# A change to a kernel

A Trainium2 kernel in raw Bass. Each change is traced through the code before it is run; then its result is given, and at the end why.

## The inputs

From the reference program:

~~~python
D_MODEL = 1024
BATCH = 1
SEQ = 512
DEPTH = 2
HEAD_DIM = 64
A_Q_HEADS = 8
A_KV_HEADS = 2
WINDOW = 128
ROPE_DIM = HEAD_DIM // 4
ROPE_THETA = 500000.0
B_HEADS = 4
B_DK = 64
B_DV = 64
C_HEADS = 4
C_DK = 64
C_DV = 64
CONV_WIDTH = 4
CHUNK = 64
D_FF = -(-8 * D_MODEL // (3 * 256)) * 256
D_MIX = A_Q_HEADS * HEAD_DIM + B_HEADS * B_DV + C_HEADS * C_DV
C_CONV_CH = C_HEADS * (2 * C_DK + C_DV)
IN_SIZES = (A_Q_HEADS * HEAD_DIM, A_KV_HEADS * HEAD_DIM, A_KV_HEADS * HEAD_DIM,
            B_HEADS * B_DK, B_HEADS * B_DK, B_HEADS * B_DV, B_HEADS * B_DV,
            C_CONV_CH, C_HEADS * C_DV, C_HEADS, C_HEADS)
D_IN = sum(IN_SIZES)
NORM_EPS = 1e-6
GRID_W = 64
CTX_LEN = 256
A_HEADS = 8
A_HEAD_DIM = 64
ROPE_THETA_2 = 10000.0
Q_BLOCK = 128
B_HEAD_DIM = 128
B_CHUNK = 128
B_CONV = 3
POOL_WINDOWS = (2, 4, 8, 16)
POOL_GROUP = D_MODEL // 4
N_EXPERTS = 16
EC_FACTOR = 2
D_EXPERT = 1024
A_Q = A_HEADS * A_HEAD_DIM
A_KV = A_KV_HEADS * A_HEAD_DIM
def setup_inputs(seed=0):
    out = dict(first_inputs(seed))
    for name, value in second_inputs(seed + 1).items():
        if name != "x":
            out[name + "_2"] = value
    return out
def setup_inputs(seed=0):
    import zlib
    import numpy as np
    out = dict(_drawn_inputs(seed))
    spreads = {}
    factors = {'attn_q_norm': 8.0,
     'attn_k_norm': 8.0,
     'attn_sinks': 8.0,
     'hgrn_out_norm': 5.556,
     'gdn_out_norm': 7.043,
     'ctx_2': 3.091,
     'g_norm1_2': 8.0,
     'g_norm2_2': 6.673,
     'g_qnorm_2': 8.0,
     'g_knorm_2': 8.0,
     'g_hnorm_2': 8.0,
     'g_final_2': 2.965}
    for name, (base, spread) in spreads.items():
        noise = np.random.default_rng([zlib.crc32(name.encode()), seed]).standard_normal(out[name].shape)
        drawn = base * np.exp(spread * noise) if base else spread * noise
        out[name] = __import__('jax').numpy.asarray(drawn.astype(out[name].dtype))
    for name, factor in factors.items():
        out[name] = (out[name] * factor).astype(out[name].dtype)
    return out
~~~

## The kernel

This version passes the check below. Parts that the changes do not touch are left out, as marked.

~~~python
from contextlib import ExitStack
import numpy as np
import concourse.bass as bass
from concourse import mybir
ALU = mybir.AluOpType
ACT = mybir.ActivationFunctionType
F32 = mybir.dt.float32
I32 = mybir.dt.int32
F32R = mybir.dt.float32r
AX = mybir.AxisListType
P = 128
D = 1024
KB = D // P
T = 512
NT = T // P
TC = 256
# ... lines 17 to 19 left out
E = 16
CAP = 2 * T // E
EPS = 1e-6
# ... lines 23 to 37 left out
PAD = 8
# ... lines 39 to 44 stand in the diff
    c = {}
# ... lines 46 to 74 left out
    first = {}
# ... lines 76 to 86 left out
    where = np.where((d < 32)[:, None], (t // 64)[None, :], (t % 64)[None, :]).astype(np.float32)
# ... lines 88 to 92 left out
    for w in POOLS:
        lo, hi = w // 2, w - 1 - w // 2
# ... lines 95 to 98 left out
    at, n = {}, 0
    for name, a in tables.items():
        at[name] = (n, n + a.shape[1])
# ... lines 102 to 141 left out
        self.weights, self.layer, self.v, self.cond, self.to = weights, layer, v, cond, to
        self.bias = f"ada_b{layer}" if weights == "ada_w" else f"b_mod{layer}"
# ... lines 144 to 159 left out
SIGNALS = {
# ... lines 161 to 170 left out
    "sq": "ScalarE: squares of a block", "sq_sum": "TensorE: the sums of squares so far",
    "rstd": "ScalarE: reciprocal root of the mean square", "xn": "VectorE: a normalised block",
# ... lines 173 to 179 stand in the diff
    "vt": "TensorE: v by tokens", "vt_sb": "ScalarE: in SBUF",
    "score": "TensorE: a head's scores", "smax": "VectorE: masked, and their maxima", "pexp": "ScalarE: exponentials",
# ... lines 182 to 226 left out
    "e_gate": "TensorE: a pair's gates", "e_up": "TensorE: its ups", "e_exp": "ScalarE: silu(gate)",
    "e_act": "VectorE: silu(gate) up", "aT": "TensorE: turned", "aT_sb": "ScalarE: in SBUF",
# ... lines 229 to 234 stand in the diff
    "m_gates": "g_gates", "m_tok": "b_v", "m_b": "b_kdT", "m_wT": "g_t", "r_tok": "g_v",
    "r_affT": "g_cum", "r_thr_rows": "g_k", "half_used": "g_k", "x_sel": "g_vn",
    "r_raw_sb": "vt_sb", "r_turned": "b_score", "m_rows": "b_score", "m_ds": "b_ds", "m_qk": "g_r", "w_att": "g_r", "m_inter": "g_brows", "m_num": "g_score",
    "m_w": "g_rhs", "lo": "g_rhs", "m_kw": "g_al",
}
def build(nc, args, out, par):
    a = args
    general, first_t, even_t, pool_t = (packed(t)[1] for t in constants())
    with ExitStack() as ctx:
# ... lines 244 to 246 left out
        def place(into, suffix, dtype):
            return {name: into.enter_context(nc.sbuf_tensor(name + suffix, [P, n], dtype)) for name, n in sizes.items()}
# ... lines 249 to 252 left out
        x, h, mix = (plain[n].rearrange("p (k t) -> p k t", k=KB) for n in ("x", "h", "mix"))
        proj_all, work, small = (plain[n] for n in ("proj", "work", "small"))
        proj = proj_all[:, :].rearrange("p (k t) -> p k t", k=23)
        ps = ctx.enter_context(nc.psum_tensor("ps", [P, 8, 512], F32))
# ... lines 257 to 263 left out
        def param(name, k=None):
            lo, hi = par[name]
            return params[:, lo:hi] if k is None else params[:, lo + k:lo + k + 1]
        def cut(buffer, start, size, **shape):
            v = buffer[:, start:start + size]
            if not shape:
                return v
            names_ = " ".join(shape)
            return v.rearrange(f"p ({names_}) -> p {names_}", **shape)
        cond = cut(small, 0, 8 * 8, v=8, k=8)
        mod = cut(small, 64, 96, w=2, v=6, k=8)
# ... lines 275 to 281 left out
        ones, ident, halves = const("ones"), const("ident"), const("halves")
        def two(buffer, at):
            return cut(buffer, at, 2 * T, b=2, t=T)
        def four(buffer, at):
            return cut(buffer, at, 4 * T, h=4, t=T)
        hbuf = h.rearrange("p k t -> p (k t)")
# ... lines 288 to 294 stand in the diff
        vtok, w_tok = cut(hbuf, 3072, 512, n=4, f=P), cut(work, 0, 2048, n=4, f=T)
        positions = work[:, 7168:7680].bitcast(I32)
# ... lines 297 to 303 left out
        b_vt, b_kdt = cut(work, 3072, 1024, c=4, f=256), cut(work, 4096, 1024, c=4, f=256)
        b_s, b_tmp = cut(work, 5120, 256, b=2, e=P), cut(work, 5376, 256, b=2, e=P)
# ... lines 306 to 312 stand in the diff
        g_s = cut(work, 7168, 256, b=2, e=P)
        g_rhs, g_vnew, g_stmp = work[:, 7424:7680], work[:, 6144:6400], cut(work, 6400, 256, b=2, e=P)
# ... lines 315 to 323 left out
        def ctx_proj(i):
# ... lines 325 to 328 left out
            at = even_t["mask_b"][1] + {0: 0, 8: 1, 9: 2}[i] * TC
# ... lines 330 to 336 left out
        m_wt_raw, m_kw, m_tmp = (cut(proj_all, 1024 * i, 1024, i=8, t=P) for i in range(3))
# ... lines 338 to 345 left out
        r_pg, x_sel, e_act = work[:, 6144:7168], cut(work, 4096, 1024, k=KB, c=P), work[:, 5120:6144]
        r_pgT, y_store = cut(hbuf, 0, 4096, i=8, t=T), cut(proj_all, 0, 8192, i=8, d=D)
# ... lines 348 to 356 stand in the diff
        def by_rows(w, rows_, half):
# ... lines 358 to 369 left out
        for l in range(2):
            for blocks in PROJ_PANELS:
# ... lines 372 to 378 stand in the diff
            for half in range(2):
# ... lines 380 to 388 left out
        for s, blocks in enumerate(EVEN_PANELS):
            if s in (2, 3):
                modulation_panels(PLANS["even"][s:s + 1])
            lo, hi = blocks[0] * P, min(blocks[-1] * P + P, 2832)
# ... lines 393 to 399 stand in the diff
        panels.append((a["w_pool_grp"][0].rearrange("g (k p) e -> p (g k) e", p=P), KB, 256))
        expert_panels(1)
        def slot(n):
            _, k, width = panels[n]
            return cut(ring, n % RING * PANEL, k * width, k=k, n=width)
# ... lines 405 to 411 stand in the diff
            at = {0: 4096, 1: 4608, 2: 0, 3: 512, 20: 3072, 21: 3584}[k]
            return work[:, at:at + T]
        def even_block(s):
            n, at, width = even_blocks[s]
            return slot(n)[:, :, at:at + width], block_hi[s % 2][:, :, 0:width]
        down_panels = 2 * (-(-FB // 4))
        def rounded(v):
            return bass.AP(tensor=halves_of[v.tensor.name], offset=v.offset, ap=v.ap)
# ... lines 420 to 425 left out
            def link(ins):
                count[0] += 1
                ins.then_inc(sem[name], 1)
                eng.wait_ge(sem[name], count[0])
            return link
        block = ctx.enter_context(nc.Block())
        @block.sync
        def _(sp):
            for n, (src, k, width) in enumerate(panels):
                if n >= RING:
                    sp.wait_ge(sem["panel_used"], n - RING + 1)
                sp.dma_start(slot(n), src).then_inc(slot_in[n % RING], 16)
# ... lines 438 to 440 left out
        def _(pe):
            due = Due(sem)
            at, free, splits = [0], [0], [0]
            def mm(o, lhsT, rhs, start, stop, signal=None, **kw):
                i = pe.matmul(o, lhsT, rhs, start=start, stop=stop, **kw)
                if signal:
                    i.then_inc(sem[signal], 1)
                elif free[0]:
                    i.then_inc(sem["panel_used"], free[0])
                    free[0] = 0
            def mm3(o, lhs, rhs, start, stop, signal=None, used=None):
                mm(o, rounded(lhs[0]), rounded(rhs[0]), start, False)
                mm(o, rounded(lhs[0]), rounded(rhs[1]), False, False, used)
                mm(o, rounded(lhs[1]), rounded(rhs[0]), False, stop, signal)
            def turn(o, i, signal=None, n=P):
                t = pe.transpose(o, i, ident[0:n, 0:n])
                if signal:
                    t.then_inc(sem[signal], 1)
            def panel():
                n = at[0]
                at[0] += 1
                pe.wait_ge(slot_in[n % RING], 16 * (n // RING + 1))
                return slot(n)
            def halved_panel():
                w = panel()
                pe.wait_ge(*due("lo"))
                splits[0] += 1
                return panel_high(splits[0] - 1), w
# ... lines 469 to 486 left out
            def mod_columns(i):
                pe.wait_ge(*due("mod_sb"))
                if i >= 2:
                    pe.wait_ge(*due("mod_ready"))
# ... lines 491 to 493 left out
            def norm(of=sq, bank=4):
                t = of.shape[2]
                for k in range(KB):
                    pe.wait_ge(*due("sq"))
                    mm(ps[:, bank, 0:t], ones, of[:, k % of.shape[1], :], k == 0, k == KB - 1, "sq_sum")
            def late_vector(plan, i):
                if i >= 2:
                    pe.wait_ge(*due("mod_ready"))
# ... lines 502 to 516 left out
            def project_halved(blocks, rhs, tail=0, signal="lin", used="proj"):
                width_ = blocks + (tail > 0)
                for m in range(width_):
                    width = P if m < blocks else tail
                    if m % 2 == 0:
                        if m:
                            free[0] += 1
                        w = halved_panel()
                    if m >= 4:
                        pe.wait_ge(*due(used))
                    s = slice(m % 2 * P, m % 2 * P + width)
                    for k in range(KB):
# ... lines 529 to 536 stand in the diff
                def sums(n):
                    pe.wait_ge(*due("gn_sq"))
                    mm(ps[:, 4 + n % 2, :], halves, in_sq[:, n % 2, :], True, True, "gn_sum")
                def rotate(b):
                    pe.wait_ge(*due("gn"))
# ... lines 542 to 545 left out
                for i, b in enumerate(PROJ_ORDER):
                    width = P if b < 22 else 8
# ... lines 548 to 555 left out
                    for k in range(KB):
                        if i == 0:
                            pe.wait_ge(*due("lo"))
# ... lines 559 to 566 left out
                free[0] += 1
# ... lines 568 to 578 stand in the diff
                    pe.wait_ge(*due("mod_ready"))
                for j in (first, first + 1):
                    w = panel()
                    for k in (2 * j, 2 * j + 1):
                        for g in range(4):
                            mm(ps[32 * g:32 * g + 32, bank, 0:256], creps[vec.cond][:, k, :],
                               w[:, k % 2, g * 256:g * 256 + 256],
                               k == 0, k == KB - 1, "mod_row" if k == KB - 1 and g == 3 else None)
                    free[0] += 1
            def mod_turn(i, bank):
                pe.wait_ge(*due("mod_sb"))
                for j in range(2):
                    turn(ps[:, bank, 256 + j * P:384 + j * P], mod_rows[:, i % 2, j * P:j * P + P], "mod_tr" if j else None)
            def windows(l):
# ... lines 593 to 616 left out
                def output(hd):
                    pe.wait_ge(*due("probT_sb"))
                    if hd == 0:
                        pe.wait_ge(*due("mod_ready"))
# ... lines 621 to 690 left out
            def delta(l):
# ... lines 692 to 697 stand in the diff
                for hd in range(H1):
# ... lines 699 to 703 left out
                for hd in range(H1):
                    for c in range(NT):
                        mm(ps[:, hd, c * P:c * P + P], g_beta[:, hd * 4 + c:hd * 4 + c + 1].to_broadcast([P, P]),
# ... lines 707 to 712 stand in the diff
                    for hd in range(H1):
                        r = slice(hd % 2 * 64, hd % 2 * 64 + 64)
# ... lines 715 to 717 left out
                        for c in range(NT):
# ... lines 719 to 733 stand in the diff
                    for half in range(2):
                        pe.wait_ge(*due("g_al"))
                        for hd in (2 * half, 2 * half + 1):
                            for c in range(NT):
# ... lines 738 to 743 stand in the diff
                        for hd in (2 * half, 2 * half + 1):
                            if half:
                                pe.wait_ge(*due("g_yt"))
                            for c in range(NT):
                                cs = slice(c * P, c * P + P)
                                mm(ps[:, 4 + hd % 2, cs], g_X[:, hd, cs], g_Y[:, hd, cs], True, True,
# ... lines 750 to 756 stand in the diff
                                for c in range(NT):
                                    cs = slice(c * P, c * P + P)
# ... lines 759 to 763 left out
                for c in range(NT):
# ... lines 765 to 768 left out
                    pe.wait_ge(*due("g_rhs"))
# ... lines 770 to 782 left out
            def swiglu():
                for jj in range(FB // 2):
                    if jj >= 2:
                        pe.wait_ge(*due("ff", 2))
                    for s in range(2):
                        w = halved_panel()
                        for j in range(2):
                            for k in range(KB):
                                if jj == s == j == 0:
                                    pe.wait_ge(*due("lo"))
# ... lines 793 to 796 left out
                for half in range(2):
                    if half:
                        pe.wait_ge(*due("ff", 2))
                    for k0 in range(0, FB, 4):
                        w = halved_panel()
                        for k in range(k0, min(k0 + 4, FB)):
                            if half == 0:
                                pe.wait_ge(*due("lo"))
# ... lines 805 to 810 left out
            def barrier():
                pe.drain().then_inc(sem["stage"], 1)
                pe.wait_ge(*due("stage", 3))
            def project_even():
                plan = PLANS["even"]
                n_c, w, held = 0, None, False
                def sums(n):
                    t = T if n < 5 else TC
                    pe.wait_ge(*due("gn_sq"))
                    mm(ps[:, 6, 0:t], halves, e_in_sq[:, n % 2, 0:t], True, True, "gn_sum")
                def rotate(b):
                    pe.wait_ge(*due("gn"))
# ... lines 823 to 825 left out
                for i, b in enumerate(EVEN_ORDER):
# ... lines 827 to 833 left out
                    pe.wait_ge(*due("lo", 6 if i == 0 else 1 + KB if i == 2 else 1))
# ... lines 835 to 990 left out
            def experts(l):
# ... lines 992 to 1071 left out
                if plan:
                    pe.wait_ge(*due("mod_ready", 2))
# ... lines 1074 to 1110 left out
            def layer(l):
# ... lines 1112 to 1115 left out
                windows(l)
# ... lines 1117 to 1129 stand in the diff
                swiglu()
# ... lines 1131 to 1148 left out
            def even_layer():
# ... lines 1150 to 1156 left out
                attention()
# ... lines 1158 to 1164 stand in the diff
                due("h", KB)
                project_halved(8, (mix, h))
# ... lines 1167 to 1175 left out
        def _(act):
# ... lines 1177 to 1182 left out
            def to(signal, ins):
                ins.then_inc(sem[signal], 1)
            def barrier():
                act.drain().then_inc(sem["stage"], 1)
                act.wait_ge(*due("stage", 3))
            splits = [0]
            def split_panel():
                n = halved[splits[0]]
# ... lines 1191 to 1205 stand in the diff
                to("cond_exp", i)
# ... lines 1207 to 1211 left out
            def split_block(s):
                src, hi = even_block(s)
# ... lines 1214 to 1220 left out
            def norm(x_, h_, scale, shift, hi=None):
# ... lines 1222 to 1231 left out
                for k in range(KB):
                    act.wait_ge(*due("xn"))
                    to("h", f(h_[:, k, :], h_[:, k, :], ACT.Identity, scale=scale[:, k:k + 1],
                              bias=0.0 if shift is None else shift[:, k:k + 1]))
# ... lines 1236 to 1238 left out
            def trig():
                act.wait_ge(*due("trig"))
# ... lines 1241 to 1246 left out
            def project_in():
                def root(n):
                    act.wait_ge(*due("gn_sum"))
                    if n >= 2:
                        act.wait_ge(*due("gn"))
# ... lines 1252 to 1255 left out
                for i, b in enumerate(PROJ_ORDER):
                    width = P if b < 22 else 8
# ... lines 1258 to 1280 left out
                    if i == 12:
                        act.wait_ge(*due("b_z"))
# ... lines 1283 to 1286 left out
                    if i == 20:
                        act.wait_ge(*due("gn", 2))
            def project_halved(blocks, dst, tail=0):
                n = blocks + (tail > 0)
                for m in range(n):
                    width = P if m < blocks else tail
                    act.wait_ge(*due("lin"))
# ... lines 1294 to 1314 stand in the diff
                    act.wait_ge(*due("krep"))
# ... lines 1316 to 1333 left out
            def row_out(i, bank):
                act.wait_ge(*due("mod_row"))
                to("mod_sb", f(mod_rows[:, i % 2, :], ps[:, bank, 0:256], ACT.Copy))
# ... lines 1337 to 1359 left out
            def delta(l):
                act.wait_ge(*due("g_gates"))
                link(f(g_sp[:, 0:32], ps[:, 7, 0:32], ACT.Copy))
                sp = g_sp[:, 0:32].rearrange("p (c g h) -> p c g h", c=4, g=2)
# ... lines 1364 to 1375 stand in the diff
                for s in range(2):
                    r = slice(64 * s, 64 * s + 64)
# ... lines 1378 to 1387 left out
                act.wait_ge(*due("g_kdiff"))
# ... lines 1389 to 1396 stand in the diff
                    to("g_t_sb", f(g_T[:, hd, :], ps[:, hd, :], ACT.Copy))
                for _ in LEVELS[:-1]:
# ... lines 1399 to 1407 stand in the diff
                act.preload_act_table_set("silu_and_others")
# ... lines 1409 to 1422 left out
                for n in range(2, down_panels):
                    act.wait_ge(*due("half_used"))
# ... lines 1425 to 1459 left out
            def project_even():
# ... lines 1461 to 1467 left out
                for i, b in enumerate(EVEN_ORDER):
                    width = P if b < 22 else 16
                    act.wait_ge(*due("lin"))
                    if i == 19:
                        act.wait_ge(*due("gn", 2))
                    if i == 20:
                        act.wait_ge(*due("gn"))
# ... lines 1475 to 1497 left out
                    if 0 <= n < 6:
                        t = T if n < 5 else TC
                        act.wait_ge(*due("gn_sum"))
                        if 2 <= n < 5:
                            act.wait_ge(*due("gn"))
# ... lines 1503 to 1519 left out
            def attention():
# ... lines 1521 to 1534 left out
                for i in range(8 * NT):
# ... lines 1536 to 1538 left out
                    bank = 4 + i % 2 * 2
# ... lines 1540 to 1542 left out
            def mlstm():
# ... lines 1544 to 1564 left out
                        to("m_wT_sb", f(m_wT, ps[:, 0:2, :].rearrange("p b (i t) -> p (b i) t", i=4), ACT.Copy))
# ... lines 1566 to 1571 stand in the diff
                act.wait_ge(*due("r_sub"))
# ... lines 1573 to 1609 left out
            def layer(l):
# ... lines 1611 to 1617 left out
                windows(l)
# ... lines 1619 to 1631 stand in the diff
                split_panel()
                swiglu()
                barrier()
            act.dma_start(stage_tables[:, 0:first_t["band0"][1]], a["first"]).then_inc(sem["const_in"], 16)
# ... lines 1636 to 1663 left out
            attention()
# ... lines 1665 to 1671 stand in the diff
            split_panel()
# ... lines 1673 to 1682 left out
        def _(dve):
            due = Due(sem)
            link = make_link(dve, "dve_step")
            tt, ts, stt = dve.tensor_tensor, dve.tensor_scalar, dve.scalar_tensor_tensor
            def to(signal, ins):
                ins.then_inc(sem[signal], 1)
            def barrier():
                dve.drain().then_inc(sem["stage"], 1)
                dve.wait_ge(*due("stage", 3))
# ... lines 1692 to 1694 left out
            def conditions(name):
# ... lines 1696 to 1699 left out
                at = 0
# ... lines 1701 to 1707 left out
            def mod_column(plan, n, late=False):
                vec = plan[n]
                dve.wait_ge(*due("mod_tr"))
                at = (6 + n % 2, 256) if late else (2 + n % 2, 0)
# ... lines 1712 to 1717 left out
                if n == len(plan) - 1:
                    dve.wait_ge(*due("mod_ready", len(plan)))
            def coefficient(w, gain, v, cond_=0):
                link(stt(out=coef[:, w, :], in0=mod[:, cond_, v, :], scalar=1.0, in1=gain, op0=ALU.add, op1=ALU.mult))
            splits = [0]
            def lower(hi, v):
                dve.wait_ge(*due("hi"))
                to("lo", tt(rounded(v), v, rounded(hi), ALU.subtract))
            def lower_panels(n=1):
                for _ in range(n):
                    lower(panel_high(splits[0]), slot(halved[splits[0]]))
                    splits[0] += 1
            def norm(x_, h_, hi=None):
                t = x_.shape[2]
                dve.wait_ge(*due("rstd"))
# ... lines 1733 to 1755 left out
            def rope_cosines():
                dve.wait_ge(*due("trig_sb"))
# ... lines 1758 to 1793 left out
            def columns_out(l, i, bank):
                vec = PLANS[f"layer{l}"][i]
                dve.wait_ge(*due("mod_tr"))
                turned = ps[:, bank, 256:512].rearrange("p (j g r) -> p g j r", j=2, g=4)
                for w, dst in enumerate(vec.to):
                    ins = tt(mod[:, dst, vec.v, :].rearrange("p (g j) -> p g j", j=2), turned[:, :, :, 16 * w],
                             param(vec.bias)[:, vec.v * KB:vec.v * KB + KB].rearrange("p (g j) -> p g j", j=2), ALU.add)
                to("mod_ready", ins)
            def coefficients(l):
                dve.wait_ge(*due("mod_ready", 6))
                coefficient(1, param(f"norm_ffn{l}"), 4)
                if l == 0:
                    coefficient(0, param("norm_mix1"), 1)
# ... lines 1807 to 1819 stand in the diff
                to("lb", ts(lb, lb, 60.0, -60.0, ALU.min, ALU.max))
# ... lines 1821 to 1876 left out
            def project_in(l):
# ... lines 1878 to 1887 left out
                def scaled(b, n, gain):
                    dve.wait_ge(*due("gn_rstd"))
# ... lines 1890 to 1933 left out
            def delta(l):
# ... lines 1935 to 1946 left out
                dve.wait_ge(*due("g_v_raw"))
                for c in range(NT):
# ... lines 1949 to 1954 stand in the diff
                    dve.wait_ge(*due("g_eg"))
# ... lines 1956 to 1966 left out
                dve.wait_ge(*due("g_kb"))
# ... lines 1968 to 1983 left out
                link(tt(g_kb, g_kb, g_eg, ALU.mult))
# ... lines 1985 to 1990 stand in the diff
                    v = g_kdt[:, c, :].rearrange("p (h e) -> p h e", h=4)
# ... lines 1992 to 1999 stand in the diff
                    if n + 1 < len(levels):
# ... lines 2001 to 2009 left out
                to("g_state", dve.memset(g_s, 0.0))
# ... lines 2011 to 2016 stand in the diff
                        link(tt(g_stmp, ps[:, 4, 0:256].rearrange("p (b e) -> p b e", b=2),
# ... lines 2018 to 2024 left out
# ... lines 2025 to 2039 stand in the diff
# ... lines 2040 to 2101 left out
            def norms_even():
                dve.wait_ge(*due("rstd"))
# ... lines 2104 to 2112 left out
                dve.wait_ge(*due("rstd"))
# ... lines 2114 to 2168 left out
            def mlstm():
# ... lines 2170 to 2219 left out
                        to("m_w", dve.tensor_reduce(m_rs, m_wt_raw, AX.X, ALU.add))
# ... lines 2221 to 2254 left out
                to("m_ss", dve.tensor_reduce(stats[:, 0:16], sqr.rearrange("p j (h e) -> p (j h) e", h=4), AX.X, ALU.add))
# ... lines 2256 to 2261 stand in the diff
                    i = stt(out=mix[:, 4 + hd, :], in0=ps[:, hd, :], scalar=param("hnorm", hd), in1=g[:, hd, :],
                            op0=ALU.mult, op1=ALU.mult)
                link(i)
            def experts(gate, l):
# ... lines 2266 to 2283 left out
                for i in range(CAP // 8):
                    src, dst = r_affT[0:E, i % 2, :], r_affT[0:E, (i + 1) % 2, :]
# ... lines 2286 to 2318 left out
                def gated(n):
# ... lines 2320 to 2336 left out
            def pooling():
                pad = cut(work, 0, 8 * (T + 2 * PAD), i=8, t=T + 2 * PAD)
                link(dve.memset(pad, 0.0))
                for g, w in enumerate(POOLS):
# ... lines 2341 to 2349 left out
                    lo = PAD - w // 2
# ... lines 2351 to 2357 left out
            def layer(l):
# ... lines 2359 to 2363 left out
                windows(l)
# ... lines 2365 to 2377 stand in the diff
                lower_panels()
# ... lines 2379 to 2448 left out
~~~

## The check

Each version is built for the chip and then run in the instruction-level simulator with its race detector on. The run must end, and the outputs must be finite and agree with the reference within bounds. A version can fail by a data race, a semaphore race, a deadlock, NaN or inf, wrong values, a read of memory that it has not written, or a refusal by the build. The simulator fills memory that was never written with NaN and refuses most reads of bytes that still belong to an earlier tile.

## Change 1, to the kernel above

~~~diff
--- before.py
+++ after.py
@@ -39,6 +39,7 @@
 EVEN_PANELS = ((6, 7), (8, 9), (10, 11), (12, 13), (18, 19), (20, 21), (22,), (0, 1), (2, 3), (4, 5), (14, 15), (16, 17))
 EVEN_ORDER = sum(EVEN_PANELS, ())
 EVEN_HEADS = 13
+OUT_HOMES = (("work", 0), ("work", 2048), ("proj", 0), ("proj", 2048))
 def constants():
     i = np.arange(P)
     row, col = i[:, None], i[None, :]
@@ -173,7 +174,7 @@
     "h": "ScalarE: a block of the modulated norm", "lin": "TensorE: a block of a projection",
     "proj": "ScalarE: that block in SBUF", "y": "TensorE: a block of the mixer's output", "y_used": "VectorE: added to x",
     "gn_sq": "ScalarE: squares", "gn_sum": "TensorE: their sums over a head", "gn_rstd": "ScalarE: reciprocal root",
-    "gn": "VectorE: a block normalised by head", "trig": "VectorE: angles", "trig_sb": "ScalarE: their sines",
+    "gn": "VectorE: a block normalised by head", "gated": "VectorE: times its gate", "trig": "VectorE: angles", "trig_sb": "ScalarE: their sines",
     "rot": "TensorE: the rotated halves", "roped": "VectorE: a block with rope",
     "krep_pad": "VectorE: zeros before the first key",
     "krep": "TensorE: a k head in both halves", "krep_sb": "ScalarE: in SBUF",
@@ -229,6 +230,7 @@
     "e_down": "TensorE: a pair's output", "y_sb": "ScalarE: in SBUF", "pooled": "VectorE: a pooled group",
 }
 TAKES = {
+    "gated": "b_z",
     "e_recip": "e_out", "e_att": "g_r", "e_rows": "g_r", "m_sp": "b_z", "m_cols": "b_f", "m_log": "b_diff", "m_ss": "b_qd", "r_sub": "g_diff",
     "m_raw": "b_ez", "m_ln": "b_lf", "m_b_sb": "g_gates_sb", "m_ws": "b_decay", "m_exp": "g_decay", "hi": "g_decay",
     "m_rs": "g_kdf", "r_exp": "g_ln", "r_affT_sb": "g_cols", "r_thr_sb": "g_k_sb", "e_exp": "ff_exp",
@@ -288,7 +290,8 @@
         sq, rstd = two(work, 1024), two(work, 2048)
         cos_t, sin_t = work[:, 0:T], work[:, T:2 * T]
         rope_a, rope_b = two(work, 3072), two(work, 4096)
-        gn_sq, gn_rstd = sq, rstd
+        gn_sq, gn_rstd = sq, two(work, 6144)
+        out_sq, out_rstd = two(work, 4096), two(work, 5120)
         krep = work[:, 5120:5120 + 2 * 640].rearrange("p (g t) -> p g t", g=2)
         prob = hbuf[:, 0:2048].rearrange("p (i n k) -> p i n k", i=2, n=4)
         probT = cut(hbuf, 2048, 1024, j=8, q=P)
@@ -306,7 +309,7 @@
         g_A, g_T, g_Y = (four(work, 2048 * i) for i in range(3))
         g_X = four(proj_all, 2048)
         g_vt, g_kdt = cut(proj_all, 4096, 1024, c=4, f=256), cut(proj_all, 5120, 1024, c=4, f=256)
-        g_kb = two(proj_all, 6144)
+        g_kb = two(proj_all, 9216)
         g_qk, g_L = four(hbuf, 0), four(hbuf, 2048)
         g_al = (four(proj_all, 0), g_L)
         g_eg = two(proj_all, 0)
@@ -348,9 +351,12 @@
         e_actT, e_tmp = cut(proj_all, 8192, 1024, k=KB, c=P), proj_all[:, 9216:10240]
         panels = []
         halved = []
-        def by_columns(w, n, width=256, halve=False):
+        out_home = {}
+        def by_columns(w, n, width=256, halve=False, homes=()):
             for n0 in range(0, n, width):
                 n1 = min(n0 + width, n)
+                if homes:
+                    out_home[len(halved)] = homes[n0 // width]
                 if halve:
                     halved.append(len(panels))
                 panels.append((w[:, n0:n1].rearrange("(k p) n -> p k n", p=P), KB, n1 - n0))
@@ -372,7 +378,7 @@
                 by_columns(a["w_in"][l][:, blocks[0] * P:min(blocks[-1] * P + P, 2824)], min(len(blocks) * P, 2824 - blocks[0] * P),
                            halve=True)
             modulation_panels(PLANS[f"layer{l}"])
-            by_columns(a["w_out"][l], D, halve=True)
+            by_columns(a["w_out"][l], D, halve=True, homes=OUT_HOMES)
             for j in range(0, FF, 256):
                 by_columns(a["w_gate"][l][:, j:j + 256], 256, halve=True)
                 by_columns(a["w_up"][l][:, j:j + 256], 256, halve=True)
@@ -393,7 +399,7 @@
             for b in blocks:
                 even_blocks.append((len(panels), b * P - lo, min(P, 2832 - b * P)))
             by_columns(a["w_in_even"][0][:, lo:hi], hi - lo)
-        by_columns(a["w_out_even"][0], D, halve=True)
+        by_columns(a["w_out_even"][0], D, halve=True, homes=OUT_HOMES)
         modulation_panels(PLANS["moe"])
         expert_panels(0)
         by_columns(a["w_in_odd"][0], D, halve=True)
@@ -405,7 +411,12 @@
         panel_hi = [cut(work, at, PANEL) for at in (5120, 1024)]
         def panel_high(s):
             _, k, width = panels[halved[s]]
+            if s in out_home:
+                where, start = out_home[s]
+                return cut(proj_all if where == "proj" else work, start, k * width, k=k, n=width)
             return cut(panel_hi[s % 2], 0, k * width, k=k, n=width)
+        def mix_high(k):
+            return h[:, (k + 4) % KB, :]
         def ff_high(k):
             if 4 <= k < 20:
                 return (mix if k < 12 else h)[:, (k - 4) % 8, :]
@@ -529,8 +540,7 @@
                         if m == 0:
                             pe.wait_ge(*due("lo"))
                         mm3(ps[0:width, m % 4, :], (w[0][:, k, s], w[1][:, k, s]), (rhs[0][:, k, :], rhs[1][:, k, :]),
-                            k == 0, k == KB - 1, signal if k == KB - 1 else None,
-                            "half_used" if signal == "y" and m % 2 and k == KB - 1 else None)
+                            k == 0, k == KB - 1, signal if k == KB - 1 else None)
                 free[0] += 1
                 due(used, min(4, width_))
             def project_in():
@@ -568,11 +578,38 @@
                 due("proj", 4)
                 due("roped", 2)
                 due("gn", 2)
-            def head_norm(n):
-                for b in range(n):
-                    pe.wait_ge(*due("gn_sq"))
-                    mm(ps[:, 4 + b % 2, :], halves, gn_sq[:, b % 2, :], True, True, "gn_sum")
-                due("gn", n)
+            def head_sum(b, of, bank):
+                pe.wait_ge(*due("gn_sq"))
+                mm(ps[:, bank, :], halves, of[:, b, :], True, True, "gn_sum")
+            def project_out(gated):
+                def block(m, w, ks):
+                    s = slice(m % 2 * P, m % 2 * P + P)
+                    for k in ks:
+                        mm3(ps[:, m % 4, :], (w[0][:, k, s], w[1][:, k, s]), (mix_high(k), mix[:, k, :]),
+                            k == 0, k == KB - 1, "y" if k == KB - 1 else None)
+                w = halved_panel()
+                for k in range(KB):
+                    pe.wait_ge(*due("lo", 2 if gated and k == 4 else 1))
+                    if gated and k == 2:
+                        head_sum(0, out_sq, 4)
+                        head_sum(1, out_sq, 5)
+                    for m in range(2):
+                        block(m, w, (k,))
+                free[0] += 1
+                for j in range(1, 4):
+                    if gated and j == 1:
+                        w = panel_high(splits[0]), panel()
+                        splits[0] += 1
+                    else:
+                        w = halved_panel()
+                    for m in (2 * j, 2 * j + 1):
+                        if m >= 4:
+                            pe.wait_ge(*due("y_used"))
+                        block(m, w, range(KB))
+                    free[0] += 1
+                due("y_used", 4)
+                if gated:
+                    due("gn", 2)
             def mod_panels(l, i, first, bank):
                 vec = PLANS[f"layer{l}"][i]
                 if first == 0 and 1 < i < 5:
@@ -692,6 +729,7 @@
                 for c in range(NT):
                     turn(ps[:, 7, c * 8:c * 8 + 8], proj[0:8, 22, c * P:c * P + P], "g_gates" if c == NT - 1 else None, 8)
                 chunk_turns(proj[:, 18:20, :], 2, 4, "g_v")
+                head_sum(0, gn_sq, 6)
                 pe.wait_ge(*due("g_g"))
                 mm(ps[:, 7, 64:80], const("upto"), g_g, True, True)
                 mm(ps[:, 7, 96:112], ones, g_g, True, True, "g_cum")
@@ -707,6 +745,8 @@
                            ident, True, True, "g_brows" if c == NT - 1 else None)
                 pe.wait_ge(*due("g_v_raw"))
                 chunk_turns(proj[:, 16:18, :], 2, 4, "g_k")
+                pe.wait_ge(*due("gn"))
+                head_sum(1, gn_sq, 6)
                 for n in range(2):
                     if n == 0:
                         pe.wait_ge(*due("g_kb"))
@@ -719,15 +759,16 @@
                             mm(ps[:, hd, c * P:c * P + P], proj[r, 16 + hd // 2, c * P:c * P + P],
                                rhs[:, c * P:c * P + P], True, True, "g_score" if c == NT - 1 else None)
                 pe.wait_ge(*due("g_acc", H1))
+                pe.wait_ge(*due("g_k_sb"))
                 for i in (4, 5):
                     for first in (0, 2):
-                        mod_panels(l, i, first, i + 2)
+                        mod_panels(l, i, first, i)
                 pe.wait_ge(*due("g_y"))
                 for hd in range(H1):
                     for c in range(NT):
                         turn(ps[:, hd, c * P:c * P + P], g_Y[:, hd, c * P:c * P + P], "g_t" if c == NT - 1 else None)
-                mod_turn(4, 6)
-                mod_turn(5, 7)
+                mod_turn(4, 4)
+                mod_turn(5, 5)
                 pe.wait_ge(*due("g_t_sb", H1))
                 for n, s in enumerate(reversed(LEVELS[:-1])):
                     last = s == LEVELS[0]
@@ -738,6 +779,8 @@
                                 cs = slice(c * P, c * P + P)
                                 mm(ps[:, hd, cs], g_al[n % 2][:, hd, cs], g_T[:, hd, cs], True, True,
                                    "g_x" if c == NT - 1 else None)
+                    if n == 0:
+                        pe.wait_ge(*due("mod_ready", 2))
                     for half in range(2):
                         for hd in (2 * half, 2 * half + 1):
                             pe.wait_ge(*due("g_x_sb"))
@@ -750,7 +793,7 @@
                                    "g_dy" if c == NT - 1 else None)
                         if not last:
                             if n == half == 0:
-                                pe.wait_ge(*due("mod_ready", 2))
+                                pe.wait_ge(*due("gn"))
                             for hd in (2 * half, 2 * half + 1):
                                 if half:
                                     pe.wait_ge(*due("g_tt"))
@@ -1117,13 +1160,9 @@
                 barrier()
                 hgrn(l)
                 barrier()
-                head_norm(2)
-                barrier()
                 delta(l)
                 barrier()
-                head_norm(2)
-                barrier()
-                project_halved(8, (h, mix), signal="y", used="y_used")
+                project_out(True)
                 barrier()
                 norm()
                 due("h", KB)
@@ -1158,7 +1197,7 @@
                 barrier()
                 mlstm()
                 barrier()
-                project_halved(8, (h, mix), signal="y", used="y_used")
+                project_out(False)
             def odd_layer():
                 barrier()
                 norm()
@@ -1191,15 +1230,27 @@
                 act.wait_ge(slot_in[n % RING], 16 * (n // RING + 1))
                 to("hi", f(rounded(panel_high(splits[0])), slot(n), ACT.Copy))
                 splits[0] += 1
-            def split_mix():
+            def split_mix(lo, hi):
+                for k in range(lo, hi):
+                    to("hi", f(rounded(mix_high(k)), mix[:, k, :], ACT.Copy))
+            def head_square(b, src, buffer):
+                to("gn_sq", f(buffer[:, b, :], src, ACT.Square))
+            def head_root(b, buffer, bank):
+                act.wait_ge(*due("gn_sum"))
+                link(f(buffer[:, b, :], ps[:, bank, :], ACT.Ln, scale=1.0 / 64, bias=EPS))
+                to("gn_rstd", f(buffer[:, b, :], buffer[:, b, :], ACT.Exp, scale=-0.5))
+            def gate_out():
+                for b in range(2):
+                    head_square(b, mix[:, 6 + b, :], out_sq)
+                split_mix(4, 6)
+                for b in range(2):
+                    head_root(b, out_rstd, 4 + b)
+                for b in range(2):
+                    act.wait_ge(*due("gated"))
+                    split_mix(6 + b, 7 + b)
+                due("gn", 2)
                 split_panel()
-                for k in range(KB):
-                    to("hi", f(rounded(h[:, k, :]), mix[:, k, :], ACT.Copy))
                 split_panel()
-                for _ in range(2):
-                    act.wait_ge(*due("half_used"))
-                    split_panel()
-                due("half_used", 2)
             def conditions(name):
                 for w, col in enumerate(sum(CONDITIONS[name], ())):
                     i = f(cond[:, w, :], param(col), ACT.Exp, scale=-1.0)
@@ -1294,21 +1345,6 @@
                     to("proj", f(dst[0:width, m, :], ps[0:width, m % 4, :], ACT.Copy))
                     if m % 2 and m + 3 < n:
                         split_panel()
-            def head_norm(src, mean):
-                n, t = src.shape[1:]
-                def squares(b):
-                    to("gn_sq", f(gn_sq[:, b % 2, 0:t], src[:, b, :], ACT.Square))
-                squares(0)
-                for b in range(n):
-                    act.wait_ge(*due("gn_sum"))
-                    if b + 1 < n:
-                        squares(b + 1)
-                    if b >= 2:
-                        act.wait_ge(*due("gn"))
-                    r = gn_rstd[:, b % 2, 0:t]
-                    link(f(r, ps[:, 4 + b % 2, 0:t], ACT.Ln, scale=1.0 / 64 if mean else 1.0, bias=EPS))
-                    to("gn_rstd", f(r, r, ACT.Exp, scale=-0.5))
-                due("gn", min(n, 2))
             def windows(l):
                 conditions(f"layer{l}")
                 for g in range(2):
@@ -1364,12 +1400,15 @@
                 beta = g_beta.rearrange("p (h c) -> p c h", c=4)
                 link(f(beta, sp[:, :, 0, :], ACT.Exp, scale=-1.0))
                 to("g_gates_sb", f(stats[:, 40:44], param(f"a_log{l}"), ACT.Exp))
-                act.wait_ge(*due("g_v"))
-                to("g_v_raw", f(g_vt, ps[:, 4:6, :].rearrange("p b (c f) -> p (b c) f", c=2), ACT.Copy))
+                head_square(0, mix[:, 4, :], gn_sq)
                 act.wait_ge(*due("g_sum"))
                 link(f(g_kdf, g_g, ACT.Abs))
                 link(f(g_kdf, g_kdf, ACT.Exp, scale=-1.0))
                 to("g_ln", f(g_kdf, g_kdf, ACT.Ln, bias=1.0))
+                act.wait_ge(*due("g_v"))
+                to("g_v_raw", f(g_vt, ps[:, 4:6, :].rearrange("p b (c f) -> p (b c) f", c=2), ACT.Copy))
+                head_root(0, gn_rstd, 6)
+                head_square(1, mix[:, 5, :], gn_sq)
                 act.wait_ge(*due("g_cum"))
                 link(f(g_gt, ps[:, 7, 64:80], ACT.Copy))
                 link(f(g_tot, ps[:, 7, 96:112], ACT.Copy))
@@ -1389,8 +1428,10 @@
                 to("g_kdf", f(g_kdf, g_kdf, ACT.Exp))
                 act.wait_ge(*due("g_k"))
                 to("g_k_sb", f(g_kdt, ps[:, 4:6, :].rearrange("p b (c f) -> p (b c) f", c=2), ACT.Copy))
-                row_out(4, 6)
-                row_out(5, 7)
+                head_root(1, gn_rstd, 6)
+                due("gn", 2)
+                row_out(4, 4)
+                row_out(5, 5)
                 due("mod_tr", 6)
                 for hd in range(H1):
                     act.wait_ge(*due("g_t"))
@@ -1399,9 +1440,14 @@
                     for hd in range(H1):
                         act.wait_ge(*due("g_x"))
                         to("g_x_sb", f(g_X[:, hd, :], ps[:, hd, :], ACT.Copy))
+                split_panel()
                 for c in range(NT):
                     act.wait_ge(*due("g_vn"))
                     to("g_vn_sb", f(g_vnew, ps[:, 1, 0:256], ACT.Copy))
+                    if c < 2:
+                        split_mix(3 * c, 3 + c)
+                    if c == 1:
+                        split_panel()
                 act.wait_ge(*due("g_ds", NT))
                 f(mix[:, 6:8, :], ps[:, 2:4, :], ACT.Copy)
             def swiglu():
@@ -1566,6 +1612,8 @@
                 act.wait_ge(*due("m_ss"))
                 link(f(stats[:, 16:32], stats[:, 0:16], ACT.Ln, scale=1.0 / P, bias=EPS))
                 to("m_rs", f(stats[:, 16:32], stats[:, 16:32], ACT.Exp, scale=-0.5))
+                split_panel()
+                split_mix(0, 4)
             def experts(l):
                 act.wait_ge(*due("r_logits"))
                 to("r_raw_sb", f(r_raw, ps[:, 0, 0:P], ACT.Copy))
@@ -1619,13 +1667,9 @@
                 barrier()
                 hgrn()
                 barrier()
-                head_norm(mix[:, 4:6, :], True)
-                barrier()
                 delta(l)
                 barrier()
-                head_norm(mix[:, 6:8, :], True)
-                barrier()
-                split_mix()
+                gate_out()
                 barrier()
                 split_panel()
                 norm(x, h, coef[:, 1, :], mod[:, 0, 3, :], mix)
@@ -1665,7 +1709,9 @@
             barrier()
             mlstm()
             barrier()
-            split_mix()
+            split_mix(4, KB)
+            for _ in range(3):
+                split_panel()
             moe_layer(0)
             act.dma_start(stage_tables[:, :], a["pool"]).then_inc(sem["pool_in"], 16)
             barrier()
@@ -1807,13 +1853,12 @@
                 else:
                     coefficient(0, param("norm10"), 1)
                     coefficient(2, param("norm10"), 1, 1)
-            def gated_out(at, gain, gate):
-                for b in range(2):
-                    m = mix[:, at + b, :]
-                    dve.wait_ge(*due("gn_rstd"))
-                    to("gn", stt(out=m, in0=m, scalar=gain, in1=gn_rstd[:, b, :], op0=ALU.mult, op1=ALU.mult))
-                    dve.wait_ge(*due("gn"))
-                    link(tt(m, m, gate[:, b, :], ALU.mult))
+            def gated_out(b, at, gain, gate, rstd_):
+                m = mix[:, at + b, :]
+                dve.wait_ge(*due("gn_rstd"))
+                to("gn", stt(out=m, in0=m, scalar=gain, in1=rstd_[:, b, :], op0=ALU.mult, op1=ALU.mult))
+                dve.wait_ge(*due("gn"))
+                return tt(m, m, gate[:, b, :], ALU.mult)
             def lower_bounds():
                 lb, rest = stats[:, 232:234], stats[:, 236:238]
                 link(tt(lb, param("lb0"), param("lb1"), ALU.subtract))
@@ -1949,6 +1994,7 @@
                     v = g_vt[:, c, :].rearrange("p (h e) -> p h e", h=4)
                     i = tt(v, v, hc(g_beta)[:, :, c:c + 1].to_broadcast([P, 4, 64]), ALU.mult)
                 link(i)
+                link(gated_out(0, 4, param(f"hgrn_norm{l}"), proj[:, 12:14, :], gn_rstd))
                 dve.wait_ge(*due("g_cols"))
                 for hd in range(H1):
                     dve.wait_ge(*due("g_rows"))
@@ -1985,6 +2031,7 @@
                 link(tt(q, q, g_eg, ALU.mult))
                 level_blocks(0)
                 link(tt(by16(g_qk), by16(g_qk), const("upto").unsqueeze(1).to_broadcast([P, 16, P]), ALU.mult))
+                link(gated_out(1, 4, param(f"hgrn_norm{l}"), proj[:, 12:14, :], gn_rstd))
                 dve.wait_ge(*due("g_kdf"))
                 dve.wait_ge(*due("g_k_sb"))
                 for c in range(NT):
@@ -1992,8 +2039,8 @@
                     i = tt(v, v, hc(g_kdf)[:, :, c:c + 1].to_broadcast([P, 4, 64]), ALU.mult)
                 link(i)
                 dve.wait_ge(*due("g_t_sb", H1))
-                columns_out(l, 4, 6)
-                columns_out(l, 5, 7)
+                columns_out(l, 4, 4)
+                columns_out(l, 5, 5)
                 for n, s in enumerate(levels):
                     if n:
                         dve.wait_ge(*due("g_x", H1))
@@ -2011,6 +2058,10 @@
                 for c in range(NT):
                     dve.wait_ge(*due("g_r"))
                     to("g_rhs", tt(g_rhs, g_vt[:, c, :], ps[:, 0, 0:256], ALU.subtract))
+                    if c in (0, 3):
+                        lower_panels()
+                    else:
+                        lower_mix(3 * c - 3, min(3 * c, 4))
                     dve.wait_ge(*due("g_ds"))
                     if c < NT - 1:
                         dve.wait_ge(*due("g_state"))
@@ -2025,15 +2076,23 @@
             def residual(gate, signal, done, blocks=range(KB)):
                 for m in blocks:
                     add(gate, m, m % 4 if signal == "y" else m, signal, done)
-            def project_out(gate):
+            def lower_mix(lo, hi):
+                for k in range(lo, hi):
+                    lower(mix_high(k), mix[:, k, :])
+            def project_out(gate, l=None):
+                if l is None:
+                    lower_mix(0, KB)
+                    lower_panels()
+                else:
+                    lower_mix(4, 6)
+                    for b in range(2):
+                        to("gated", gated_out(b, 6, param(f"gdn_norm{l}"), proj[:, 20:22, :], out_rstd))
+                    dve.wait_ge(*due("gated", 2))
+                    lower_mix(6, KB)
                 lower_panels()
-                for k in range(KB):
-                    lower(h[:, k, :], mix[:, k, :])
+                residual(gate, "y", "y_used", range(0, 2))
                 lower_panels()
-                for n in range(4):
-                    if n < 2:
-                        lower_panels()
-                    residual(gate, "y", "y_used", range(2 * n, 2 * n + 2))
+                residual(gate, "y", "y_used", range(2, KB))
             def add(gate, m, bank, signal, done):
                 dve.wait_ge(*due(signal))
                 to(done, stt(out=x[:, m, :], in0=ps[:, bank, :], scalar=gate[:, m:m + 1], in1=x[:, m, :],
@@ -2256,6 +2315,7 @@
                 dve.wait_ge(*due("m_rs"))
                 hs = m_h.rearrange("p j (h e) -> p (j h) e", h=4)
                 to("m_h", tt(hs, hs, stats[:, 16:32].unsqueeze(2).to_broadcast([P, 16, P]), ALU.mult))
+                lower_panels()
                 g = proj[:, 18:22, :]
                 for hd in range(4):
                     dve.wait_ge(*due("m_hT"))
@@ -2365,13 +2425,9 @@
                 barrier()
                 hgrn(l)
                 barrier()
-                gated_out(4, param(f"hgrn_norm{l}"), proj[:, 12:14, :])
-                barrier()
                 delta(l)
                 barrier()
-                gated_out(6, param(f"gdn_norm{l}"), proj[:, 20:22, :])
-                barrier()
-                project_out(mod[:, 0, 2, :])
+                project_out(mod[:, 0, 2, :], l)
                 barrier()
                 lower_panels()
                 norm(x, h, mix)
~~~

### Trace

1. The hunks in order.
   - `OUT_HOMES` gives the four `w_out` panels fixed high-part homes: work 0, work 2048, proj 0, proj 2048.
   - Signal "gated" is added and takes the semaphore of "b_z".
   - `gn_rstd` moves to work 6144. `out_sq` is at work 4096 and `out_rstd` at work 5120. `g_kb` moves from proj 6144 to proj 9216.
   - `by_columns` records `out_home`, `panel_high` consults it, and `mix_high(k)` is `h[:, (k + 4) % KB, :]`.
   - TensorE: the "half_used" increment and `head_norm` go. `head_sum` and `project_out(gated)` arrive. In `delta`, head sums use bank 6 and modulation moves from banks 6, 7 to 4, 5, with waits on "g_k_sb", "mod_ready" and "gn".
   - ScalarE: `split_mix(lo, hi)`, `head_square`, `head_root` and `gate_out` arrive. In `delta` there are squares, roots, two panel splits and the splits of mix 0 to 3. `mlstm` ends with a split.
   - VectorE: `gated_out` works per block, `lower_panels` and `lower_mix` enter the chunk loop of `delta`, `project_out` is rewritten, and `mlstm` lowers one panel.
   - The three `layer` bodies lose matching barriers.

2. Does the removed HGRN stage keep its gate, proj blocks 12 and 13 (columns 6144 to 7167)? The old `g_kb` covered exactly those columns. The new one covers 9216 to 10239, blocks 18 and 19. TensorE reads these in `chunk_turns(proj[:, 18:20, :], 2, 4, "g_v")`. VectorE passes `dve.wait_ge(*due("g_v_raw"))`, which follows "g_v", and the printed uses of `g_kb` come after it. The first writing line is left out.

3. Bank 6 in `delta`. `head_sum(0, gn_sq, 6)` is read by `head_root(0, gn_rstd, 6)`. TensorE waits "gn" before `head_sum(1, gn_sq, 6)`, and that "gn" follows "gn_rstd", so the first root has read the bank. The second "gn" is waited in the level loop at `n == half == 0`. Within the printed lines bank 6 is ordered.

4. Banks 4 and 5. ScalarE reads them to produce "g_k_sb", and TensorE now waits for that before `mod_panels(l, i, first, i)`. VectorE reads the turned columns and raises "mod_ready", and TensorE waits for two of those before the products into `4 + hd % 2`. This orders the reuse.

5. Could the early stage of `delta` deadlock? ScalarE squares block 4, waits "g_sum", then "g_v", then "gn_sum" 1. TensorE does the v turns, then `head_sum(0)`, which waits "gn_sq" 1, already issued. VectorE raises "g_sum" before its "g_v_raw" wait. The second round has TensorE waiting "gn" 1 from VectorE, which needs only "gn_rstd" 1. No cycle shows.

6. Order of hi and lo around `w_out`. ScalarE raises hi for p0, m0, m1, m2 (c=0), m3 and p1 (c=1). VectorE lowers p0 (c=0), m0 to m2 (`lower_mix(0, 3)` at c=1), m3 (`lower_mix(3, 4)` at c=2), p1 (c=3). The sequences agree. Afterwards come m4 to m7, p2, p3. `project_out(True)` waits p0, m0 to m3, then two at k=4 (p1, m4), m5 to m7, then p2 and p3. That list agrees too.

7. The overwritten homes. `mix_high(0..3)` is hbuf 2048 to 4095, which is `g_L` and `g_al[1]`. ScalarE writes it after the last "g_x", which TensorE raises after reading `g_al`. Mix blocks 4 to 7 use `h[0..3]`, the home of `g_qk`, and wait for the barrier. The reader of work 2048 (`g_T`) in the chunk loop would sit in lines 770 to 782, left out.

8. Semaphore identity of the new increments inside the chunk loop. `TAKES` holds `"m_w": "g_rhs", "lo": "g_rhs"`, so "lo" and "g_rhs" are one semaphore. Formerly no "lo" was raised between two "g_rhs" in this loop. Now VectorE raises, per chunk, with B the value at loop entry:
   - c=0: `to("g_rhs", ...)` gives B+1, `lower_panels()` gives B+2.
   - c=1: "g_rhs" gives B+3, `lower_mix(0, 3)` gives B+4, B+5, B+6.
   - c=2: "g_rhs" gives B+7, `lower_mix(3, 4)` gives B+8.
   - c=3: "g_rhs" gives B+9, `lower_panels()` gives B+10.

9. What does TensorE wait for? Its loop has `pe.wait_ge(*due("g_rhs"))` once per chunk, with no hunk around it. Hence the thresholds are B+1, B+2, B+3, B+4, unless a left-out unchanged line advances the count. Such a line would have had no "lo" to account for in the passing version. The later list in step 6 starts with p0 as though the earlier values were four plain "g_rhs". The totals come out equal, but the pairing inside the loop does not.

10. Running c=1. VectorE reached B+2 during c=0, before its wait for "g_ds" and before raising "g_state". TensorE then computes the first product into bank 0, raises "g_r", and asks for B+2, which is already met. It goes straight on to the product that consumes `g_rhs` (work 7424 to 7679). VectorE only begins `tt(g_rhs, g_vt[:, c, :], ps[:, 0, 0:256], ALU.subtract)` after seeing that same "g_r". Nothing orders the TensorE read against this write. For c=2 the threshold B+3 is the "g_rhs" of c=1, so the fault repeats, and c=3 likewise.

11. Is another wait in the way? The ScalarE copy `g_vnew` follows "g_vn", downstream of the bad read. "g_state" concerns the previous chunk. Neither holds the TensorE read back. Is it instead a semaphore race? All increments on this semaphore here come from VectorE, in one queue order, so value B+2 always comes from the same instruction. The wait is deterministic and merely names the wrong one. The effect is an unordered pair of accesses to SBUF.

12. "hi" takes "g_decay" in the same way. ScalarE raises both and VectorE waits for both. The level loop separates them, with every printed wait in the order of raising. "gated" on "b_z" has VectorE waiting `due("gated", 2)`. The removed "half_used" increments and `due` counts balance at four each.

13. The `mlstm` tail writes work 0 to 2047 and h blocks 4 to 7 while `m_h` is still in use. The place of `m_h` is left out, so nothing is concluded there.

14. Weighing. The met-first fault is in layer 0, `delta`, c=1: TensorE reads `g_rhs` on a count supplied by the "lo" of panel 0, while VectorE writes `g_rhs`. It holds on every schedule, since that "lo" precedes "g_state". Stale values would follow, but the race detector should report the unordered pair first. The forecast is a data race on `g_rhs`.

Verdict before the run: it fails with a data race (chance of passing: 5 in 100).

### Result

The version failed with a data race.

~~~text
RaceCondition: Single-core race (core 0)
WRITE(work) without proper synchronization with prior op READ(work) which is PE instruction #1598, but this WRITE is only synchronized with PE instructions through #1597.
Prior Instruction I-3142 :  PE Matmult wait:S[g_rhs]>=22 out=[dt.float32@ps_set+512:[[4096, 128], [1, 64]]] in=[dt.float32@work_set+7424:[[7680, 128], [1, 64]], dt.float32@work_set+4224:[[7680, 128], [1, 128]]] start_tensor_calc=True stop_tensor_calc=True tile_size=(128, 128) tile_position=(0, 0) 
Current Instruction I-18063 : DVE TensorTensor wait:S[g_r]>=10 out=[dt.float32@work_set+7424:[[7680, 128], [1, 256]]] in=[dt.float32@proj_set+4352:[[11776, 128], [1, 256]], dt.float32@ps_set:[[4096, 128], [1, 256]]] op=AluOpType.subtract  update:S[g_rhs]++1
~~~

## Trying a fix

Steps 8 to 10 found it: PE #1598, chunk 1, waits `S[g_rhs]>=22`, a count that panel 0's "lo" supplies, so the DVE write at work 7424 races. TensorE must count each "lo" between two "g_rhs", and `project_out` must not count those again.

~~~diff
--- before.py
+++ after.py
@@ -590,5 +590,6 @@
                 w = halved_panel()
                 for k in range(KB):
-                    pe.wait_ge(*due("lo", 2 if gated and k == 4 else 1))
+                    if not gated or k >= 4:
+                        pe.wait_ge(*due("lo"))
                     if gated and k == 2:
                         head_sum(0, out_sq, 4)
@@ -810,5 +811,5 @@
                     for b in range(2):
                         mm(ps[:, 0, b * P:b * P + P], g_kb[:, b, cs], g_s[:, b, :], True, True, "g_r" if b else None)
-                    pe.wait_ge(*due("g_rhs"))
+                    pe.wait_ge(*due("g_rhs", (1, 2, 4, 2)[c]))
                     for hd in range(H1):
                         mm(ps[:, 1, hd * 64:hd * 64 + 64], g_Y[:, hd, cs], g_rhs[:, hd * 64:hd * 64 + 64],
~~~

The chunk waits become B+1, B+3, B+7 and B+9, each the matching "g_rhs". The wait in `halved_panel` then takes B+10, four waits cover mix blocks 4 to 7, and two cover the last panels: 16 in all, as raised. The printed order shows no new cycle. The main risk is a second fault in the left-out parts, such as `m_h` in `mlstm` or the count of "gated" on "b_z". Chance of passing: 66 in 100.

The patched version passed the check.

The pass confirms that the recounted waits close the race and that the totals agree through the rest of the run; the patched version was not run on a chip. The patch cures the fault and gives up no split that the change moved into `delta`. It ties `(1, 2, 4, 2)` by hand to the order of the lowers; the entry in `TAKES` is another place to mend. The doubts about `m_h` and "gated" showed no fault.

## Why change 1 failed

The rule comes from the code: on a shared semaphore a wait names a count and not a signal, so the count that a wait names has to include every increment raised before the one it needs, and that one. Before the change no "lo" fell between two "g_rhs" of the chunk loop, so one count per chunk named the right subtract.

The engines run in parallel and synchronise only through semaphores (the Trainium skill, architecture page), so a chip could read old or half-written `g_rhs`.

The trace in hindsight. The forecast was right. Steps 8 to 10 decided it: the recount B+1 to B+10 holds, and the message confirms c=1.

Step 5 rested on left-out lines for where "g_sum" is raised. Steps 9, 10 and 14 rested on left-out lines for whether anything beside the printed wait advances the count in the chunk loop, and for the role of "g_state". The message confirms the missing order, but not that the count was already met on every schedule. The pass of the patched version settles, for the simulator, the doubts about bank 6, banks 4 and 5, the early cycle, `g_kb`, `g_T` and the place of `m_h`.

To carry over. When a change raises a signal inside a loop, look up whether it shares a semaphore with a signal that loop waits for, and recount each threshold per trip: an uncounted increment raised before the one that a wait needs can let that wait pass early.
